# A change to a kernel

A Trainium2 kernel in raw Bass. Each change is traced through the code before it is run; then its result is given, and at the end why.

## The inputs

From the reference program:

~~~python
D_MODEL = 1024
BATCH = 1
SEQ = 256
DEPTH = 2
DEC_BATCH = 8
DEC_SEQ = 1
PAST_LEN = 1024
PAGE_SIZE = 128
N_A_LAYERS = DEPTH // 2
N_B_LAYERS = DEPTH - N_A_LAYERS
CHUNK = 128
D_SGU = 2 * D_MODEL
SGU_GROUPS = 8
SGU_GROUP_DIM = D_SGU // SGU_GROUPS
N_HEADS = 16
QK_NOPE_DIM = 128
QK_ROPE_DIM = 64
V_HEAD_DIM = 128
Q_LORA_RANK = 384
KV_LORA_RANK = 256
ROPE_THETA = 10000.0
D_FF = -(-8 * D_MODEL // (3 * 256)) * 256
ATTN_SCALE = (QK_NOPE_DIM + QK_ROPE_DIM) ** -0.5
EPS = 1e-6
Q_BLOCK = 128
kernel_name = "yoco_chunk_sgu_mla_decoder_step"
_drawn_inputs = setup_inputs
def setup_inputs(seed: int = 0) -> dict:
    key = jax.random.key(seed)
    ks = jax.random.split(key, 26)
    f32 = jnp.float32
    def w(k, shape, fan_in):
        return jax.random.normal(k, shape, f32) * fan_in ** -0.5
    def gain(k, shape):
        return 1.0 + 0.05 * jax.random.normal(k, shape, f32)
    n_pages = PAST_LEN // PAGE_SIZE
    n_used = DEC_BATCH * n_pages
    n_phys = n_used + max(1, n_used // 4)
    perm = jax.random.permutation(ks[3], n_phys)[:n_used]
    page_table = perm.reshape(DEC_BATCH, n_pages).astype(jnp.int32)
    return {
        "x_prompt": jax.random.normal(ks[0], (BATCH, SEQ, D_MODEL), f32),
        "x_sample": jax.random.normal(ks[1], (DEC_BATCH, DEC_SEQ, D_MODEL), f32),
        "cache_kv_latent": jax.random.normal(ks[2], (n_phys, PAGE_SIZE, KV_LORA_RANK), f32),
        "cache_k_rope": jax.random.normal(ks[4], (n_phys, PAGE_SIZE, QK_ROPE_DIM), f32),
        "page_table": page_table,
        "norm_mix": gain(ks[5], (DEPTH, D_MODEL)),
        "sgu_w_in": w(ks[6], (N_A_LAYERS, D_MODEL, 2 * D_SGU), D_MODEL),
        "sgu_v_norm": gain(ks[7], (N_A_LAYERS, D_SGU)),
        "sgu_w_s": 0.5 * w(ks[8], (N_A_LAYERS, SGU_GROUPS, CHUNK, CHUNK), CHUNK),
        "sgu_b_s": 1.0 + 0.1 * jax.random.normal(ks[9], (N_A_LAYERS, SGU_GROUPS, CHUNK), f32),
        "sgu_w_out": w(ks[10], (N_A_LAYERS, D_SGU, D_MODEL), D_SGU),
        "norm_ffn": gain(ks[11], (DEPTH, D_MODEL)),
        "ffn_w_in": w(ks[12], (DEPTH, D_MODEL, 2 * D_FF), D_MODEL),
        "ffn_w_out": w(ks[13], (DEPTH, D_FF, D_MODEL), D_FF),
        "kv_norm": gain(ks[14], (D_MODEL,)),
        "w_dkv": w(ks[15], (D_MODEL, KV_LORA_RANK + QK_ROPE_DIM), D_MODEL),
        "kv_latent_norm": gain(ks[16], (KV_LORA_RANK,)),
        "w_uk": w(ks[17], (KV_LORA_RANK, N_HEADS, QK_NOPE_DIM), KV_LORA_RANK),
        "w_uv": w(ks[18], (KV_LORA_RANK, N_HEADS, V_HEAD_DIM), KV_LORA_RANK),
        "w_dq": w(ks[19], (N_B_LAYERS, D_MODEL, Q_LORA_RANK), D_MODEL),
        "q_norm": gain(ks[20], (N_B_LAYERS, Q_LORA_RANK)),
        "w_uq": w(ks[21], (N_B_LAYERS, Q_LORA_RANK, N_HEADS * (QK_NOPE_DIM + QK_ROPE_DIM)), Q_LORA_RANK),
        "w_o": w(ks[22], (N_B_LAYERS, N_HEADS * V_HEAD_DIM, D_MODEL), N_HEADS * V_HEAD_DIM),
        "final_norm": gain(ks[23], (D_MODEL,)),
    }
def setup_inputs(seed=0):
    import zlib
    import numpy as np
    out = dict(_drawn_inputs(seed))
    spreads = {}
    factors = {'q_norm': 8.0}
    for name, (base, spread) in spreads.items():
        noise = np.random.default_rng([zlib.crc32(name.encode()), seed]).standard_normal(out[name].shape)
        drawn = base * np.exp(spread * noise) if base else spread * noise
        out[name] = __import__('jax').numpy.asarray(drawn.astype(out[name].dtype))
    for name, factor in factors.items():
        out[name] = (out[name] * factor).astype(out[name].dtype)
    return out
~~~

## The kernel

This version passes the check below. Parts that the changes do not touch are left out, as marked.

~~~python
from contextlib import ExitStack
import numpy as np
import concourse.bass as bass
from concourse import mybir
F32 = mybir.dt.float32
F32R = mybir.dt.float32r
I32 = mybir.dt.int32
ACT = mybir.ActivationFunctionType
ALU = mybir.AluOpType
AX = mybir.AxisListType.X
P = 128
D = 1024
NP_, NS = 256, 8
T = NP_ + NS
# ... lines 15 to 17 left out
GROUPS = 8
FF = 2816
KF = FF // P
H = 16
PAIRS = H // 2
LAT, ROPE, NOPE = 256, 64, 128
KL = LAT // P
# ... lines 25 to 31 stand in the diff
PAST = 1024
THETA = 10000.0
BLK = 8
SLAB = BLK * P
RING = 4
AHEAD = 3
BANKS = 4
FO = 3
STAGES = {}
_s = _n = 0
for _name, _chunks, _slabs in (("v", KS, KS), ("u", KS, KS), ("so", KD, 2 * KD), ("fi0", 2 * KF, 2 * KF),
                               ("fo0", KD, FO * KD), ("dq", KQ, KQ), ("kv", 4, 4), ("hd", 8 * PAIRS, 2 * PAIRS),
# ... lines 44 to 48 left out
NORMS = [("mix0", D, KD), ("v", DS, KS), ("ffn0", D, KD), ("mix1", D, KD), ("q", QR, KQ), ("lat", LAT, KL),
# ... lines 50 to 53 left out
STEPS = 5
def wait(eng, sem, c, i=0, k=0):
    if isinstance(i, int):
        if c + k * i > 0:
# ... lines 58 to 64 stand in the diff
            return c.enter_context(nc.sbuf_tensor(name, shape, dt))
        def sem(name):
            return ctx.enter_context(nc.semaphore(name))
        ps = ctx.enter_context(nc.psum_tensor("ps", [P, 8, 512], F32))
# ... lines 69 to 74 left out
        ident = sb("ident", [P, P])
        ones = sb("ones", [P, P])
        Ra = sb("Ra", [P, T])
        Rb = sb("Rb", [P, T])
        Rc = sb("Rc", [P, T])
        ms = sb("ms", [P, T])
        yr = sb("yr", [P, T])
        yy = sb("yy", [P, T])
        acc = sb("acc", [P, T])
        sq = sb("sq", [P, 2, T])
        tt = sb("tt", [P, 3, T])
# ... lines 86 to 88 left out
        gl = sb("gl", [P, KL, 1])
        gq = sb("gq", [P, KQ, 1])
        tab = sb("tab", [1, NS * PAGES], I32)
        G = {"mix0": 0, "mix1": 1, "ffn0": 2, "ffn1": 3, "kv": 4, "final": 5}
# ... lines 93 to 99 stand in the diff
            wshi = sb("wshi", [P, GROUPS, P], F32R, a)
            wslo = sb("wslo", [P, GROUPS, P], F32R, a)
            bsb = sb("bsb", [P, GROUPS, P], c=a)
            ws00 = sb("ws00", [P, GROUPS, 1], c=a)
            vn = sb("vn", [P, 2, NP_], c=a)
            vs = sb("vs", [P, KS, NS], c=a)
# ... lines 106 to 112 left out
        with ExitStack() as f:
# ... lines 114 to 116 left out
        uvhi = sb("uvhi", [P, H * KL, P], F32R)
        uvlo = sb("uvlo", [P, H * KL, P], F32R)
        cT = sb("cT", [P, KL, T])
        kr = sb("kr", [P, T])
# ... lines 121 to 130 stand in the diff
        rih = sb("rih", [P, 2, 2])
        ohi = sb("ohi", [P, H, T], F32R)
        olo = sb("olo", [P, H, T], F32R)
# ... lines 134 to 140 stand in the diff
            with ExitStack() as b1:
                uvraw = sb("uvraw", [P, H * KL, P], c=b1)
            with ExitStack() as b2:
                qnhi = sb("qnhi", [P, 2, T], F32R, b2)
                qnlo = sb("qnlo", [P, 2, T], F32R, b2)
                qrhi = sb("qrhi", [P, T], F32R, b2)
# ... lines 147 to 174 stand in the diff
        psum_read = sem("psum_read")
        sq_done, acc_done, sum_done, root_done, norm_step, rms_ready = map(
            sem, ("sq_done", "acc_done", "sum_done", "root_done", "norm_step", "rms_ready"))
        xhi_done, xlo_done = map(sem, ("xhi_done", "xlo_done"))
        gelu_done, wshi_done, wslo_done, vn_done, vs_done, vt_done, vthi_done, vtlo_done = map(
            sem, ("gelu_done", "wshi_done", "wslo_done", "vn_done", "vs_done", "vt_done", "vthi_done", "vtlo_done"))
        mix_done, mixr_done, mbs_done, gt_done, ghi_done, glo_done = map(
            sem, ("mix_done", "mixr_done", "mbs_done", "gt_done", "ghi_done", "glo_done"))
        silu_done, act_done, ahi_done, alo_done = map(sem, ("silu_done", "act_done", "ahi_done", "alo_done"))
        cqhi_done, cqlo_done, rope_step, kr_done, krz_done, krhi_done, krlo_done = map(
            sem, ("cqhi_done", "cqlo_done", "rope_step", "kr_done", "krz_done", "krhi_done", "krlo_done"))
        c_done, cthi_done, ctlo_done, cn_done, cnhi_done, cnlo_done, cns_done, rcs_done, uvhi_done, uvlo_done = map(
            sem, ("c_done", "cthi_done", "ctlo_done", "cn_done", "cnhi_done", "cnlo_done", "cns_done", "rcs_done",
                  "uvhi_done", "uvlo_done"))
        q_done, qnhi_done, qnlo_done, qr_done, qrhi_done, qrlo_done, qlhi_done, qs_done = map(
            sem, ("q_done", "qnhi_done", "qnlo_done", "qr_done", "qrhi_done", "qrlo_done", "qlhi_done", "qs_done"))
        sc_done, sm_done, max_done, nm_done, exp_done, ri_done, pn_done, pt_done, pthi_done, ptlo_done = map(
            sem, ("sc_done", "sm_done", "max_done", "nm_done", "exp_done", "ri_done", "pn_done", "pt_done",
# ... lines 193 to 211 stand in the diff
            sp.dma_start(h[:], xT.rearrange("(k p) t -> p k t", p=P)).then_inc(h_in, 16)
            sp.dma_start(gn[:].rearrange("p g k o -> p (g k o)"), gains).then_inc(gains_in, 16)
            def load(c, i=0, k=0):
                wait(sp, lo_ready, c - RING + 1, i, k)
                sp.dma_start(raw[:, c % RING, :], w_stream[i * k + c if k else c]).then_inc(raw_ready[c % RING], 16)
            for c in range(RING):
                load(c)
            sp.dma_start(tab[:], table).then_inc(tab_in, 16)
            first = (STAGES["wo"][0] + AHEAD + RING) // RING
            with sp.Fori(1, first) as i:
                for c in range(RING):
                    load(c, i, RING)
            done = first * RING
            for c in range(done, STAGES["wo"][0] + AHEAD + RING):
# ... lines 226 to 243 stand in the diff
            with sp.Fori(0, (SLABS - done) // RING) as i:
                for c in range(RING):
                    load(done + c, i, RING)
            for c in range(done + (SLABS - done) // RING * RING, SLABS):
                load(c)
            for m in range(0, KD, 2):
                sp.wait_ge(y_done, m + 2)
                sp.dma_start(y_out[:, m:m + 2, :], h[:, m:m + 2, :]).then_inc(y_saved, 16)
            sp.wait_ge(y_saved, 16 * KD // 2)
        @block.gpsimd
        def _(pool):
            pool.dma_start(gv[:].rearrange("p k o -> p (k o)"), v_gain).then_inc(sgu_in, 16)
# ... lines 256 to 260 left out
            pool.dma_start(gl[:].rearrange("p k o -> p (k o)"), lat_gain).then_inc(rope_in, 16)
            pool.dma_start(gq[:].rearrange("p k o -> p (k o)"), q_gain).then_inc(rope_in, 16)
            pool.memset(ones[:], 1.0).then_inc(const_done, 1)
            pool.memset(eps[:], EPS).then_inc(const_done, 1)
            pool.memset(ident[:], 0.0).then_inc(const_done, 1)
            pool.memset(mask[:], 0.0).then_inc(const_done, 1)
            pool.memset(masks[:], 0.0).then_inc(const_done, 1)
            pool.wait_ge(const_done, 5)
            pool.affine_select(out=ident[:], in_=ident[:], compare_op=ALU.not_equal, fill=1.0, base=0,
                               pattern=[[-1, P]], channel_multiplier=1).then_inc(const_done, 1)
            for at in (0, 2 * P):
                pool.affine_select(out=mask[:, at:at + P], in_=mask[:, at:at + P], compare_op=ALU.is_ge, fill=NEG,
# ... lines 273 to 279 stand in the diff
                               pattern=[[0, GROUPS], [1, P]], channel_multiplier=-1).then_inc(wsm_done, 1)
            pool.wait_ge(vs_done, KS)
            pool.dma_start(v_out, vs[:]).then_inc(v_saved, 16)
            wait(pool, slab_used, STAGES["dq"][0])
            pool.dma_start(uvraw[:], w_uv).then_inc(uv_in, 16)
            pool.wait_ge(c_done, KL)
# ... lines 286 to 291 stand in the diff
        def _(act):
            def split(c, i=0, k=0):
                if isinstance(i, int) and c + k * i >= SLABS:
# ... lines 295 to 297 left out
                act.activation(whi[:, c % RING, :], raw[:, c % RING, :], ACT.Copy).then_inc(hi_ready, 1)
            def square(q, m, src, i=0, k=0):
                wait(act, acc_done, ACC0[q] + m - 1, i, k)
                act.activation(sq[:, m % 2, :], src, ACT.Square).then_inc(sq_done, 1)
            def root(name):
# ... lines 303 to 305 left out
                act.activation(yr[:], ps[:, 4, 0:T], ACT.Sqrt, bias=eps[:, 0:1],
                               scale=1.0 / NORMS[q][1]).then_inc(root_done, 1)
            def prepare(name, m, i=0, k=0):
                at = i * k + m if k else m
# ... lines 310 to 312 left out
                act.activation(xhi[:, at, :], h[:, at, :], ACT.Copy,
                               scale=gn[:, G[name], at, :]).then_inc(xhi_done, 1)
                if name == "mix1":
                    act.activation(x2hi[:, at, :], h[:, at, :], ACT.Copy,
                                   scale=gn[:, G["kv"], at, :]).then_inc(xhi_done, 1)
# ... lines 318 to 420 left out
            def pair(p, i=0, k=0, q=True, back=True):
                hd = lambda e: 2 * p + e
                n = HD_N + 8 * p
                if back:
                    for e in range(2):
                        wait(act, nm_done, hd(e) - 1, i, 2 * k)
                        for part, (lo, hi_) in enumerate(((0, P), (P, 3 * P))):
                            act.activation(pr[:, e, lo:hi_], pr[:, e, lo:hi_], ACT.Exp, bias=nmh[:, e, part:part + 1],
                                           accum_out=rsh[:, e, part:part + 1]).then_inc(exp_done, 1)
# ... lines 430 to 456 left out
                if back:
                    for e in range(2):
                        wait(act, uv_done, hd(e) - 1, i, 2 * k)
                        act.activation(ohi[:, i * (2 * k) + (hd(e) - 2) if k else hd(e) - 2, 0:NP_], ps[:, 6 + e, 0:NP_],
                                       ACT.Copy).then_inc(ohi_done, 1)
            act.wait_ge(cn_done, 2)
            act.activation(cNhi[:].rearrange("p a b -> p (a b)"), ps[:, 6, :], ACT.Copy).then_inc(cnhi_done, 1)
            act.wait_ge(uv_in, 16)
            act.activation(uvhi[:], uvraw[:], ACT.Copy).then_inc(uvhi_done, 1)
            pair(0, back=False)
            pair(1)
            with act.Fori(0, PAIRS // 2 - 1) as i:
# ... lines 469 to 494 stand in the diff
            residual("wo", "ffn1", 2, 4, KD)
            ffn_in(1)
            residual("fo1", "final", FO, 4, KD)
            root("final")
        @block.vector
        def _(dve):
            def lo_of(out, full, hi):
                return dve.tensor_tensor(out, full, hi.bitcast(F32), ALU.subtract)
            def split(c, i=0, k=0):
                if isinstance(i, int) and c + k * i >= SLABS:
# ... lines 505 to 528 left out
            def prepare(name, m, i=0, k=0):
                at = i * k + m if k else m
# ... lines 531 to 612 left out
            def residual(stage, name, per, unroll):
                s0, n0 = STAGES[stage]
                def chunk(m, i, k):
                    at = i * k + m if k else m
# ... lines 617 to 661 left out
            for d in range(KQ):
                dve.wait_ge(slab_used, s0 + d + 1)
                scaled(tt[:, d, :], n0 + d, Ra)
# ... lines 665 to 667 left out
                dve.scalar_tensor_tensor(out=cqlo[:, d, :], in0=tt[:, d, :], scalar=gq[:, d, :],
                                         in1=cqhi[:, d, :].bitcast(F32), op0=ALU.mult,
                                         op1=ALU.subtract).then_inc(cqlo_done, 1)
            s0, n0 = STAGES["kv"]
            for e in range(2):
# ... lines 673 to 679 stand in the diff
                    scaled(cT[:, e, :], n0 + e, Ra)
                    split(s0 + e + AHEAD)
                    if e == 0:
                        inverse_root("q", Rb)
                    add_square(NQ["lat"], e)
                else:
                    scaled(tt[:, e - KL, :], n0 + e, Ra)
                    split(s0 + e + AHEAD)
            dve.wait_ge(psum_read, n0 + 4)
            dve.tensor_tensor(tt[:, 0, :], tt[:, 0, :], cosb[:], ALU.mult).then_inc(rope_step, 1)
            dve.tensor_tensor(tt[:, 1, :], tt[:, 1, :], sinb[:], ALU.mult).then_inc(rope_step, 1)
# ... lines 691 to 712 left out
            def pair(p, i=0, k=0, q=True, back=True):
                hd = lambda e: 2 * p + e
# ... lines 715 to 733 left out
                if q:
                    split(HD_S + 2 * p + AHEAD, i, 2 * k)
                    for e in range(2):
                        wait(dve, q_done, 6 * p + e + 1, i, 6 * k)
                        scaled(tt[:, e, :], n + e, Rb)
                    for e in range(2):
                        wait(dve, qnhi_done, hd(e) + 1, i, 2 * k)
                        lo_of(qnlo[:, e, :], tt[:, e, :], qnhi[:, e, :]).then_inc(qnlo_done, 1)
                    wait(dve, q_done, 6 * p + 3, i, 6 * k)
                    scaled(tt[:, 2, :], n + 2, ms)
                    wait(dve, q_done, 6 * p + 4, i, 6 * k)
                    scaled(sq[:, 0, :], n + 3, yy)
                    wait(dve, psum_read, n + 4, i, 8 * k)
                    dve.tensor_tensor(sq[:, 1, :], tt[:, 2, :], sq[:, 0, :], ALU.add).then_inc(qr_done, 1)
# ... lines 748 to 754 stand in the diff
                        wait(dve, pthi_done, hd(e) - 1, i, 2 * k)
                        lo_of(ptlo[:, e, :], ps[:, 6 + e, 0:3 * P], pthi[:, e, :]).then_inc(ptlo_done, 1)
                if q:
                    for e in range(2):
                        for c in range(KL):
                            bank = (n + 4 + 2 * e + c) % BANKS
                            wait(dve, qlhi_done, 4 * p + 2 * e + c + 1, i, 4 * k)
                            dve.tensor_copy(qsl[:, c, :, i * (2 * k) + hd(e) if k else hd(e)],
                                            ps[:, bank, NP_:T]).then_inc(qs_done, 1)
                            lo_of(qllo[:, e, c, :], ps[:, bank, 0:T], qlhi[:, e, c, :]).then_inc(psum_read, 1)
                if back:
                    for e in range(2):
                        wait(dve, olhi_done, hd(e) - 1, i, 2 * k)
                        lo_of(ollo[:, e].rearrange("p c k -> p (c k)"), ps[:, 6 + e, :],
# ... lines 769 to 771 left out
                if back:
                    for e in range(2):
                        wait(dve, ohi_done, hd(e) - 1, i, 2 * k)
                        at = i * (2 * k) + (hd(e) - 2) if k else hd(e) - 2
                        lo_of(olo[:, at, 0:NP_], ps[:, 6 + e, 0:NP_], ohi[:, at, 0:NP_]).then_inc(olo_done, 1)
            pair(0, back=False)
            pair(1)
            with dve.Fori(0, PAIRS // 2 - 1) as i:
# ... lines 780 to 829 stand in the diff
            residual("wo", "ffn1", 2, 4)
            ffn_in(1)
            residual("fo1", "final", FO, 4)
            inverse_root("final", Ra)
            for m in range(KD):
                dve.scalar_tensor_tensor(out=h[:, m, :], in0=h[:, m, :], scalar=gn[:, G["final"], m, :], in1=Ra[:],
                                         op0=ALU.mult, op1=ALU.mult).then_inc(y_done, 1)
        @block.tensor
        def _(pe):
# ... lines 839 to 842 left out
            def main(c, n, blocks, rhs, i=0, ks=0, kn=0, ready=None):
                wait(pe, psum_read, n - BANKS + 1, i, kn)
                out = ps[:, n % BANKS, 0:T]
                for b in range(blocks):
# ... lines 847 to 852 left out
                    last = passes(out, whi[:, s % RING, w], wlo[:, s % RING, w], *rhs(b), b == 0, b == blocks - 1)
# ... lines 854 to 871 left out
            def mix(u_, i):
                slot = u_ % 2
# ... lines 874 to 876 left out
                for a in range(2):
                    last = passes(ps[:, 7, a * P:a * P + P], vthi[:, slot, a, :], vtlo[:, slot, a, :],
                                  wshi[:, g, :], wslo[:, g, :], True, True)
                last.then_inc(mix_done, 1)
            def u_chunk(u_, i):
                first = isinstance(i, int) and u_ == 0
# ... lines 883 to 956 left out
            def scores(p, i=0, k=0):
                wait(pe, qrlo_done, p + 1, i, k)
                for e in range(2):
                    wait(pe, psum_read, HD_N + 8 * p + 6 + 2 * e, i, 8 * k)
                    wait(pe, sm_done, 2 * p + e - 1, i, 2 * k)
                    for lo, width, q0 in ((0, P, 0), (P, 2 * P, P)):
# ... lines 963 to 967 left out
                        last = passes(out, qrhi[:, qs], qrlo[:, qs], krzhi[:, e, 0:width], krzlo[:, e, 0:width],
                                      False, True)
                    last.then_inc(sc_done, 1)
            def turn(p, i=0, k=0):
                for e in range(2):
                    hd = 2 * p - 2 + e
                    wait(pe, pn_done, 2 * hd + 2, i, 4 * k)
                    wait(pe, olo_done, hd - 1, i, 2 * k)
                    for b in range(3):
                        last = pe.transpose(ps[:, 6 + e, b * P:b * P + P], pr[:, e, b * P:b * P + P], ident[:])
                    last.then_inc(pt_done, 1)
            def attend(p, i=0, k=0):
                for e in range(2):
                    wait(pe, ptlo_done, 2 * p - 1 + e, i, 2 * k)
                    for c in range(KL):
# ... lines 983 to 985 left out
                        last = passes(ps[:, 6 + e, c * NP_ + P:(c + 1) * NP_], cNhi[:, 1, w], cNlo[:, 1, w],
# ... lines 987 to 989 left out
            for kb in range(2):
                for c in range(KL):
                    last = pe.transpose(ps[:, 6, kb * LAT + c * P:kb * LAT + c * P + P], cT[:, c, kb * P:kb * P + P], ident[:])
            last.then_inc(cn_done, 1)
            for c in range(KL):
                last = pe.transpose(ps[0:NS, 7, c * P:c * P + P], cT[:, c, NP_:T], ident[:])
            last.then_inc(cn_done, 1)
            pe.wait_ge(cqlo_done, KQ)
            def out_of_latent(p, i=0, k=0):
                for e in range(2):
                    hd = 2 * p - 2 + e
                    wait(pe, ollo_done, hd + 1, i, 2 * k)
                    for c in range(KL):
                        last = passes(ps[:, 6 + e, 0:NP_], uvhi[:, 2 * hd + c, :], uvlo[:, 2 * hd + c, :],
# ... lines 1004 to 1013 left out
            for p in range(1, PAIRS):
# ... lines 1015 to 1018 left out
                scores(p)
                out_of_latent(p)
            turn(PAIRS)
# ... lines 1022 to 1085 stand in the diff
                    last = passes(ps[:, 0, hd * NS:hd * NS + NS], uvhi[:, 2 * hd + c, :], uvlo[:, 2 * hd + c, :],
                                  olshi[:, c, hd, :], olslo[:, c, hd, :], c == 0, c == KL - 1)
            last.then_inc(uvs_done, 1)
            pe.wait_ge(olos_done, 1)
# ... lines 1090 to 1092 left out
def _slabs(w, per_chunk):
    K, M = w.shape
    w = w.reshape(K // P, P, M // P, P).transpose(2, 0, 1, 3)
# ... lines 1096 to 1099 left out
def _rope_columns(w):
    half = ROPE // 2
    return w, np.concatenate([w[..., half:], w[..., :half]], axis=-1)
def kernel(**inputs):
# ... lines 1104 to 1128 left out
    w_stream = np.concatenate(parts, axis=0)
    assert w_stream.shape[0] == SLABS
    rows = lambda g: np.ascontiguousarray(g.reshape(-1, P).T)
    gains = np.stack([x["norm_mix"][0], x["norm_mix"][1], x["norm_ffn"][0], x["norm_ffn"][1], x["kv_norm"],
# ... lines 1133 to 1136 left out
    cos, sin = np.cos(angle).astype(f32), np.sin(angle).astype(f32)
    arrays = {
        "xT": np.concatenate([x["x_prompt"].reshape(NP_, D), x["x_sample"].reshape(NS, D)]).T,
        "w_stream": w_stream,
        "w_uv": x["w_uv"].reshape(KL, P, H, P).transpose(1, 2, 0, 3).reshape(P, H * KL, P),
        "gains": gains.reshape(6, KD, P).transpose(2, 0, 1).reshape(P, 6 * KD),
        "v_gain": rows(x["sgu_v_norm"][0]),
        "lat_gain": rows(x["kv_latent_norm"]),
        "q_gain": rows(x["q_norm"][0]),
        "wsT": x["sgu_w_s"][0].transpose(2, 0, 1),
        "ws00_in": np.broadcast_to(x["sgu_w_s"][0][:, 0, 0], (P, GROUPS)),
# ... lines 1148 to 1154 stand in the diff
    outs = {"y_out": (P, KD, T), "c_out": (P, KL, T), "kr_out": (ROPE, T), "v_out": (P, KS, NS)}
    nc = bacc.Bacc("TRN2", target_bir_lowering=False, num_devices=1)
    args = [nc.dram_tensor(k, a.shape, mybir.dt.from_np(a.dtype), kind="ExternalInput").ap() for k, a in arrays.items()]
    args += [nc.dram_tensor(k, shape, F32, kind="ExternalOutput").ap() for k, shape in outs.items()]
    build(nc, *args)
    r = run(nc, [arrays], core_ids=[0]).results[0]
    def tokens(a):
        return np.ascontiguousarray(a.transpose(2, 1, 0).reshape(a.shape[2], -1))
    y, c, v = tokens(r["y_out"]), tokens(r["c_out"]), tokens(r["v_out"])
    krot = np.ascontiguousarray(r["kr_out"].T)
    return (y[:NP_][None], y[NP_:][:, None], c[:NP_][None], krot[:NP_][None], c[NP_:][:, None], krot[NP_:][:, None],
            v[None, :, None])
~~~

## The check

Each version is built for the chip and then run in the instruction-level simulator with its race detector on. The run must end, and the outputs must be finite and agree with the reference within bounds. A version can fail by a data race, a semaphore race, a deadlock, NaN or inf, wrong values, a read of memory that it has not written, or a refusal by the build. The simulator fills memory that was never written with NaN and refuses most reads of bytes that still belong to an earlier tile.

## Change 1, to the kernel above

~~~diff
--- before.py
+++ after.py
@@ -25,7 +25,8 @@
 QR = 384
 KQ = QR // P
 PAGES, PHYS = 8, 80
-ROW = LAT + ROPE
+KEYT = LAT + ROPE
+HALF = PAGES // 2
 SCALE = float((NOPE + ROPE) ** -0.5)
 EPS = 1e-6
 NEG = -3.0e38
@@ -58,7 +59,7 @@
             eng.wait_ge(sem, c + k * i)
     else:
         eng.wait_ge(sem, i * k + c if k else c)
-def build(nc, xT, w_stream, w_uv, gains, v_gain, lat_gain, q_gain, wsT, ws00_in, bs, cosT, sinT, cache, table,
+def build(nc, xT, w_stream, w_uv, gains, v_gain, lat_gain, q_gain, wsT, ws00_in, bs, cosT, sinT, keysT, rows, table,
           y_out, c_out, kr_out, v_out):
     with ExitStack() as ctx:
         def sb(name, shape, dt=F32, c=ctx):
@@ -93,7 +94,7 @@
         cosb = sb("cosb", [P, T])
         sinb = sb("sinb", [P, T])
         mask = sb("mask", [P, 3 * P])
-        masks = sb("masks", [NS, NS, H])
+        masks = sb("masks", [H, NS, NS])
         with ExitStack() as a:
             v = sb("v", [P, KS, T], c=a)
             wsraw = sb("wsraw", [P, GROUPS, P], c=a)
@@ -121,10 +122,12 @@
         cThi = sb("cThi", [P, KL, NP_], F32R)
         cTlo = sb("cTlo", [P, KL, NP_], F32R)
         cNs = sb("cNs", [NS, LAT])
-        cNhi = sb("cNhi", [P, 2, LAT], F32R)
-        cNlo = sb("cNlo", [P, 2, LAT], F32R)
-        krzhi = sb("krzhi", [P, 2, NP_], F32R)
-        krzlo = sb("krzlo", [P, 2, NP_], F32R)
+        with ExitStack() as n:
+            cNhi = sb("cNhi", [P, 2, LAT], F32R, n)
+            cNlo = sb("cNlo", [P, 2, LAT], F32R, n)
+            krzhi = sb("krzhi", [P, 2, NP_], F32R, n)
+            krzlo = sb("krzlo", [P, 2, NP_], F32R, n)
+        rows0 = sb("rows0", [P, PAGES, LAT])
         mxh = sb("mxh", [P, 2, 2])
         nmh = sb("nmh", [P, 2, 2])
         rsh = sb("rsh", [P, 2, 2])
@@ -134,7 +137,7 @@
         x2hi = ohi[:, 0:KD, :]
         x2lo = olo[:, 0:KD, :]
         qsl = sb("qsl", [P, KL, NS, H])
-        qsr = sb("qsr", [P, NS, H])
+        qsr = sb("qsr", [P, 2, NS, H])
         with ExitStack() as b:
             cqhi = sb("cqhi", [P, KQ, T], F32R, b)
             cqlo = sb("cqlo", [P, KQ, T], F32R, b)
@@ -147,28 +150,38 @@
                 qrlo = sb("qrlo", [P, T], F32R, b2)
                 qlhi = sb("qlhi", [P, 2, KL, T], F32R, b2)
                 qllo = sb("qllo", [P, 2, KL, T], F32R, b2)
+                b2_end = sb("b2_end", [P, 1], c=b2)
                 pr = sb("pr", [P, 2, 3 * P], c=b2)
         pthi = xhi[:, 4:7, :].rearrange("p a b -> p (a b)")[:, 0:6 * P].rearrange("p (e k) -> p e k", e=2)
         ptlo = xlo[:, 4:7, :].rearrange("p a b -> p (a b)")[:, 0:6 * P].rearrange("p (e k) -> p e k", e=2)
         olhi = xhi[:, 0:4, :].rearrange("p a b -> p (a b)")[:, 0:8 * P].rearrange("p (e c k) -> p e c k", e=2, c=KL)
         ollo = xlo[:, 0:4, :].rearrange("p a b -> p (a b)")[:, 0:8 * P].rearrange("p (e c k) -> p e c k", e=2, c=KL)
-        NPG = PAGES + 1
-        page = sb("page", [P, 2, PAGES, ROW])
-        pgL = sb("pgL", [P, PAGES, KL, P])
-        pgR = sb("pgR", [ROPE, PAGES, P])
-        ss = sb("ss", [P, NPG, H])
-        pp = sb("pp", [P, NPG, H])
-        pm = sb("pm", [P, H])
-        psm = sb("psm", [P, H])
-        mxc = sb("mxc", [H, 1])
-        dg = sb("dg", [H, H])
-        ri = sb("ri", [P, H])
-        ols = tt[:, 0:1, 0:KL * H * NS].rearrange("p a (c h s) -> p (a c) h s", c=KL, h=H)
+        kt = sb("kt", [P, 2, PAGES, KEYT])
+        pr_end = sb("pr_end", [P, 2 * 3 * P + P // 2])
+        rows1 = sb("rows1", [P, PAGES, LAT])
+        row_of = (rows0, rows1)
+        qf = sb("qf", [P, 2, 4, H])
+        nm = sb("nm", [H, 2, 1])
+        rs = sb("rs", [H, 2, 3])
+        rt = sb("rt", [H, 1])
+        ri = sb("ri", [H, 2, 1])
+        mxs = sb("mxs", [H, 1])
+        mxn = sb("mxn", [H, NS, 1])
+        nsc = sb("nsc", [H, NS, NS])
+        probs = (sq[0:H].rearrange("p a t -> p (a t)")[:, 0:HALF * P],
+                 tt[0:H].rearrange("p a t -> p (a t)")[:, 0:HALF * P])
+        probs_new = tt[0:H].rearrange("p a t -> p (a t)")[:, HALF * P:HALF * P + NS]
+        pT = yr[:, 0:PAGES * H].rearrange("p (g h) -> p g h", g=PAGES)
+        pT_new = yr[0:NS, PAGES * H:(PAGES + 1) * H]
+        os_ = (ms[0:H, 0:LAT], yy[0:H, 0:LAT])
+        ns_row = tt[0:NS, 2, 0:NS * H]
+        ols = Rc[:, 0:NS * KL * H].rearrange("p (s x) -> p s x", s=NS)
         olshi = xhi[:, 7:8, 0:KL * H * NS].rearrange("p a (c h s) -> p (a c) h s", c=KL, h=H)
         olslo = xlo[:, 7:8, 0:KL * H * NS].rearrange("p a (c h s) -> p (a c) h s", c=KL, h=H)
         raw_ready = [sem(f"raw_ready{r}") for r in range(RING)]
         h_in, gains_in, sgu_in, rope_in, uv_in, tab_in = map(sem, ("h_in", "gains_in", "sgu_in", "rope_in", "uv_in", "tab_in"))
-        page_ready = [sem(f"page_ready{r}") for r in range(2)]
+        keys_ready = [sem(f"keys_ready{r}") for r in range(2)]
+        rows_ready = [sem(f"rows_ready{r}") for r in range(2)]
         v_saved, ckr_saved, y_saved = map(sem, ("v_saved", "ckr_saved", "y_saved"))
         const_done, wsm_done = map(sem, ("const_done", "wsm_done"))
         hi_ready, lo_ready, slab_used = map(sem, ("hi_ready", "lo_ready", "slab_used"))
@@ -193,19 +206,19 @@
                   "pthi_done", "ptlo_done"))
         pv_done, olhi_done, ollo_done, uv_done, ohi_done, olo_done = map(
             sem, ("pv_done", "olhi_done", "ollo_done", "uv_done", "ohi_done", "olo_done"))
-        tr_done, ev_act, ev_dve, ssc_done, ssr_done, pm_done, mxt_done, mxc_done, dg_done, mxb_done = map(
-            sem, ("tr_done", "ev_act", "ev_dve", "ssc_done", "ssr_done", "pm_done", "mxt_done", "mxc_done",
-                  "dg_done", "mxb_done"))
-        sub_done, sexp_done, psm_done, ssum_done, sri_done, spv_done, ols_done, olshi_done, olslo_done = map(
-            sem, ("sub_done", "sexp_done", "psm_done", "ssum_done", "sri_done", "spv_done", "ols_done", "olshi_done",
-                  "olslo_done"))
+        snT_done, snr_done, snt_done, nsc_done, mxn_done, qsr_done, qf_done = map(
+            sem, ("snT_done", "snr_done", "snt_done", "nsc_done", "mxn_done", "qsr_done", "qf_done"))
+        ssc_done, mxs_done, snm_done, sexp_done, srt_done, sri_done, spt_done, ptc_done, spv_done, os_done = map(
+            sem, ("ssc_done", "mxs_done", "snm_done", "sexp_done", "srt_done", "sri_done", "spt_done", "ptc_done",
+                  "spv_done", "os_done"))
+        olt_done, ols_done, olshi_done, olslo_done = map(sem, ("olt_done", "ols_done", "olshi_done", "olslo_done"))
         uvs_done, ohis_done, olos_done, y_done = map(sem, ("uvs_done", "ohis_done", "olos_done", "y_done"))
         X0 = {"mix0": 0, "ffn0": KD, "mix1": 2 * KD, "ffn1": 4 * KD}
         HD_S, HD_N = STAGES["hd"]
-        def turned(b):
-            if b < 4:
-                return (pgL[:, 2 * b:2 * b + 2].rearrange("p a c k -> p (a c k)"), ps[:, b, :])
-            return (pgR[:, 4 * (b - 4):4 * (b - 4) + 4].rearrange("p a k -> p (a k)"), ps[0:ROPE, b, :])
+        def pages_of(e, t, i, out, source, ready):
+            for g in range(PAGES):
+                at = e.value_load(tab[0:1, bass.ds(i * (2 * PAGES) + (t * PAGES + g), 1)], min_val=0, max_val=PHYS - 1)
+                e.dma_start(out[:, g, :], source[at]).then_inc(ready, 16)
         block = ctx.enter_context(nc.Block())
         @block.sync
         def _(sp):
@@ -226,18 +239,15 @@
                 load(c)
             done = STAGES["wo"][0] + AHEAD + RING
             sp.wait_ge(tab_in, 16)
-            wait(sp, olo_done, H)
-            def load_pages(t, i):
-                wait(sp, spv_done, t - 1, i, 2)
-                for g in range(PAGES):
-                    at = sp.value_load(tab[0:1, bass.ds(i * (2 * PAGES) + (t * PAGES + g), 1)],
-                                       min_val=0, max_val=PHYS - 1)
-                    sp.dma_start(page[:, t, g, :], cache[at]).then_inc(page_ready[t], 16)
+            sp.wait_ge(sc_done, H)
+            def load_keys(t, i):
+                wait(sp, ssc_done, t - 1, i, 2)
+                pages_of(sp, t, i, kt[:, t], keysT, keys_ready[t])
             for t in range(2):
-                load_pages(t, 0)
+                load_keys(t, 0)
             with sp.Fori(1, NS // 2) as i:
                 for t in range(2):
-                    load_pages(t, i)
+                    load_keys(t, i)
             while done % RING:
                 load(done)
                 done += 1
@@ -273,7 +283,7 @@
                                    base=0, pattern=[[-1, P]], channel_multiplier=1).then_inc(const_done, 1)
             for sign in (1, -1):
                 pool.affine_select(out=masks[:], in_=masks[:], compare_op=ALU.is_ge, fill=NEG, base=0,
-                                   pattern=[[-sign, NS], [0, H]], channel_multiplier=sign).then_inc(const_done, 1)
+                                   pattern=[[-sign, NS], [sign, NS]], channel_multiplier=0).then_inc(const_done, 1)
                 pool.wait_ge(const_done, 9 if sign == 1 else 10)
             pool.wait_ge(sgu_in, 64)
             pool.affine_select(out=wsraw[:], in_=wsraw[:], compare_op=ALU.is_ge, fill=0.0, base=0,
@@ -286,6 +296,16 @@
             pool.dma_start(c_out, cT[:]).then_inc(ckr_saved, 16)
             pool.wait_ge(kr_done, 1)
             pool.dma_start(kr_out, kr[0:ROPE, :]).then_inc(ckr_saved, 16)
+            pool.wait_ge(tab_in, 16)
+            def load_rows(t, i):
+                wait(pool, spv_done, t - 1, i, 2)
+                pages_of(pool, t, i, row_of[t], rows, rows_ready[t])
+            pool.wait_ge(pv_done, H)
+            for t in range(2):
+                load_rows(t, 0)
+            with pool.Fori(1, NS // 2) as i:
+                for t in range(2):
+                    load_rows(t, i)
             pool.wait_ge(v_saved, 16)
             pool.wait_ge(ckr_saved, 32)
         @block.scalar
@@ -469,26 +489,29 @@
                 for p in (2, 3):
                     pair(p, i, 2)
             pair(PAIRS, q=False)
-            def sample(t, i, new=True, back=True):
-                if new:
-                    for b in (0, 2, 4):
-                        wait(act, tr_done, 6 * t + b + 1, i, 12)
-                        evacuate(act, b).then_inc(ev_act, 1)
-                if back:
-                    wait(act, sub_done, t, i, 2)
-                    wait(act, spv_done, t - 1, i, 2)
-                    act.activation(pp[:], ss[:], ACT.Exp).then_inc(sexp_done, 1)
-            def evacuate(e, b):
-                out, src = turned(b)
-                return e.activation(out, src, ACT.Copy)
+            def exponentials(t, i):
+                wait(act, snm_done, t + 1, i, 2)
+                wait(act, spt_done, t, i, 2)
+                for half in range(2):
+                    act.activation(probs[half], ps[0:H, 2 * t + half, :], ACT.Exp, bias=nm[:, t, :], scale=SCALE,
+                                   accum_out=rs[:, t, half:half + 1]).then_inc(sexp_done, 1)
+                act.activation(probs_new, nsc[:, i * 2 + t, :], ACT.Exp, bias=nm[:, t, :], scale=SCALE,
+                               accum_out=rs[:, t, 2:3]).then_inc(sexp_done, 1)
+            def take_out(t, i):
+                o = t % 2
+                wait(act, olt_done, t + 1, i, 2)
+                act.activation(ols[:, i * 2 + t, :], ps[:, 7, o * KL * H:(o + 1) * KL * H],
+                               ACT.Copy).then_inc(ols_done, 1)
             for t in range(2):
-                sample(t, 0, back=t > 0)
+                exponentials(t, 0)
             with act.Fori(1, NS // 2) as i:
                 for t in range(2):
-                    sample(t, i)
-            sample(NS, 0, new=False)
+                    exponentials(t, i)
+                    take_out(t - 2, i)
+            take_out(NS - 2, 0)
+            take_out(NS - 1, 0)
             act.wait_ge(ols_done, NS)
-            act.activation(olshi, ols, ACT.Copy).then_inc(olshi_done, 1)
+            act.activation(olshi, ols.rearrange("p s (c h) -> p c h s", c=KL), ACT.Copy).then_inc(olshi_done, 1)
             act.wait_ge(uvs_done, 1)
             act.activation(ohi[:, :, NP_:T], ps[:, 0, 0:H * NS].rearrange("p (a b) -> p a b", a=H),
                            ACT.Copy).then_inc(ohis_done, 1)
@@ -673,7 +696,7 @@
                 other = slice(64 * (1 - e), 64 * (1 - e) + 64)
                 dve.memset(krzhi[other, e, :].bitcast(F32), 0.0).then_inc(krz_done, 1)
                 dve.memset(krzlo[other, e, :].bitcast(F32), 0.0).then_inc(krz_done, 1)
-            dve.memset(qsr[ROPE:P], 0.0).then_inc(qs_done, 1)
+            dve.memset(qsr[ROPE:P, 0], 0.0).then_inc(qs_done, 1)
             for e in range(4):
                 dve.wait_ge(slab_used, s0 + e + 1)
                 if e < KL:
@@ -748,7 +771,7 @@
                     wait(dve, qrhi_done, p + 1, i, k)
                     lo_of(qrlo[:], sq[:, 1, :], qrhi[:]).then_inc(qrlo_done, 1)
                     for e in range(2):
-                        dve.tensor_copy(qsr[0:ROPE, :, i * (2 * k) + hd(e) if k else hd(e)],
+                        dve.tensor_copy(qsr[0:ROPE, 0, :, i * (2 * k) + hd(e) if k else hd(e)],
                                         sq[64 * e:64 * e + 64, 1, NP_:T]).then_inc(qs_done, 1)
                 if back:
                     for e in range(2):
@@ -780,50 +803,58 @@
                 for p in (2, 3):
                     pair(p, i, 2)
             pair(PAIRS, q=False)
-            dve.memset(ss[:, PAGES, :], NEG).then_inc(ssr_done, 1)
-            dve.wait_ge(ssr_done, 1)
-            def sample(t, i, new=True, back=True):
-                if new:
-                    for b in (1, 3, 5):
-                        wait(dve, tr_done, 6 * t + b + 1, i, 12)
-                        out, src = turned(b)
-                        dve.tensor_copy(out, src).then_inc(ev_dve, 1)
-                if back:
-                    wait(dve, mxt_done, t, i, 2)
-                    dve.tensor_reduce(mxc[:], ps[0:H, 7, 0:P], AX, ALU.max).then_inc(mxc_done, 1)
-                    wait(dve, mxc_done, t, i, 2)
-                    dve.tensor_scalar(dg[:], ident[0:H, 0:H], mxc[:, 0:1], None, ALU.mult).then_inc(dg_done, 1)
-                    wait(dve, mxb_done, t, i, 2)
-                    dve.tensor_tensor(ss[:], ss[:], ps[:, 7, P:P + H].unsqueeze(1).broadcast_to([P, NPG, H]),
-                                      ALU.subtract).then_inc(sub_done, 1)
-                    wait(dve, sexp_done, t, i, 2)
-                    dve.tensor_reduce(psm[:], pp[:].rearrange("p g a -> p a g"), AX, ALU.add).then_inc(psm_done, 1)
-                    wait(dve, ssum_done, t, i, 2)
-                    dve.reciprocal(ri[:], ps[:, 7, P + H:P + 2 * H]).then_inc(sri_done, 1)
-                    wait(dve, sri_done, t, i, 2)
-                    wait(dve, spv_done, t, i, 2)
-                    dve.tensor_tensor(ols[:, :, :, i * 2 + t - 1],
-                                      ps[:, 6, 256:256 + KL * H].rearrange("p (c a) -> p c a", c=KL),
-                                      ri[:].unsqueeze(1).broadcast_to([P, KL, H]), ALU.mult).then_inc(ols_done, 1)
-                if new:
-                    wait(dve, ssc_done, t + 1, i, 2)
-                    if back:
-                        dve.memset(ss[:, PAGES, :], NEG).then_inc(ssr_done, 1)
-                        wait(dve, ssr_done, 3 * t + 1, i, 6)
-                    dve.tensor_scalar(ss[:, 0:PAGES, :].rearrange("p g a -> p (g a)"), ps[:, 6, 0:PAGES * H], SCALE, None,
-                                      ALU.mult).then_inc(ssr_done, 1)
-                    dve.scalar_tensor_tensor(out=ss[0:NS, PAGES, :], in0=ps[0:NS, 6, PAGES * H:NPG * H], scalar=SCALE,
-                                             in1=masks[:, i * 2 + t, :], op0=ALU.mult, op1=ALU.add).then_inc(ssr_done, 1)
-                    wait(dve, ssr_done, 3 * t + 3, i, 6)
-                    dve.tensor_reduce(pm[:], ss[:].rearrange("p g a -> p a g"), AX, ALU.max).then_inc(pm_done, 1)
-            for t in range(2):
-                sample(t, 0, back=t > 0)
+            dve.wait_ge(qs_done, 6 * PAIRS + 1)
+            dve.memset(qsr[0:ROPE, 1], 0.0).then_inc(qsr_done, 1)
+            dve.tensor_copy(qsr[ROPE:P, 1], qsr[0:ROPE, 0]).then_inc(qsr_done, 1)
+            dve.wait_ge(snT_done, 1)
+            dve.tensor_copy(ns_row, ps[0:NS, 4, 0:NS * H]).then_inc(snr_done, 1)
+            dve.wait_ge(snt_done, 1)
+            dve.tensor_tensor(nsc[:].rearrange("p a b -> p (a b)"), ps[0:H, 5, 0:NS * NS],
+                              masks[:].rearrange("p a b -> p (a b)"), ALU.add).then_inc(nsc_done, 1)
+            dve.wait_ge(nsc_done, 1)
+            dve.tensor_reduce(mxn[:].rearrange("p a b -> p (a b)"), nsc[:], AX, ALU.max).then_inc(mxn_done, 1)
+            dve.wait_ge(mxn_done, 1)
+            dve.wait_ge(qsr_done, 2)
+            def queries_of(t, i):
+                wait(dve, ssc_done, t - 1, i, 2)
+                at = i * 2 + t
+                dve.tensor_copy(qf[:, t, 0:KL, :], qsl[:, :, at, :]).then_inc(qf_done, 1)
+                dve.tensor_copy(qf[:, t, KL:4, :], qsr[:, :, at, :]).then_inc(qf_done, 1)
+            def maximum(t, i):
+                o = t % 2
+                wait(dve, ssc_done, t + 1, i, 2)
+                dve.tensor_reduce(mxs[:], ps[0:H, 2 * o:2 * o + 2, :].rearrange("p b k -> p (b k)"), AX,
+                                  ALU.max).then_inc(mxs_done, 1)
+                wait(dve, mxs_done, t + 1, i, 2)
+                dve.tensor_scalar(nm[:, o, :], mxs[:], mxn[:, i * 2 + t, :], -SCALE, ALU.max, ALU.mult).then_inc(snm_done, 1)
+            def rest(t, i):
+                o = t % 2
+                wait(dve, spt_done, t + 1, i, 2)
+                wait(dve, spv_done, t, i, 2)
+                dve.tensor_copy(pT, ps[:, 5, 0:PAGES * H].rearrange("p (g h) -> p g h", g=PAGES)).then_inc(ptc_done, 1)
+                dve.tensor_copy(pT_new, ps[0:NS, 5, PAGES * H:(PAGES + 1) * H]).then_inc(ptc_done, 1)
+                dve.tensor_reduce(rt[:], rs[:, o, :], AX, ALU.add).then_inc(srt_done, 1)
+                wait(dve, srt_done, t + 1, i, 2)
+                dve.reciprocal(ri[:, o, :], rt[:]).then_inc(sri_done, 1)
+                wait(dve, sri_done, t + 1, i, 2)
+                wait(dve, spv_done, t + 1, i, 2)
+                dve.tensor_scalar(os_[o], ps[0:H, 6, o * LAT:(o + 1) * LAT], ri[:, o, :], None,
+                                  ALU.mult).then_inc(os_done, 1)
+            queries_of(0, 0)
+            queries_of(1, 0)
+            maximum(0, 0)
             with dve.Fori(1, NS // 2) as i:
-                for t in range(2):
-                    sample(t, i)
-            sample(NS, 0, new=False)
+                queries_of(0, i)
+                maximum(-1, i)
+                rest(-2, i)
+                queries_of(1, i)
+                maximum(0, i)
+                rest(-1, i)
+            maximum(NS - 1, 0)
+            rest(NS - 2, 0)
+            rest(NS - 1, 0)
             dve.wait_ge(olshi_done, 1)
-            lo_of(olslo, ols, olshi).then_inc(olslo_done, 1)
+            lo_of(olslo, ols.rearrange("p s (c h) -> p c h s", c=KL), olshi).then_inc(olslo_done, 1)
             dve.wait_ge(ohis_done, 1)
             lo_of(olo[:, :, NP_:T], ps[:, 0, 0:H * NS].rearrange("p (a b) -> p a b", a=H),
                   ohi[:, :, NP_:T]).then_inc(olos_done, 1)
@@ -1022,64 +1053,68 @@
             attend(PAIRS)
             out_of_latent(PAIRS)
             pe.wait_ge(qs_done, 6 * PAIRS + 1)
-            def turn_pages(t, i, slot):
-                wait(pe, page_ready[slot], 16 * PAGES * (t // 2 + 1), i, 16 * PAGES)
-                wait(pe, ev_act, 3 * t, i, 6)
-                wait(pe, ev_dve, 3 * t, i, 6)
-                for b in range(4):
-                    for z in range(4):
-                        last = pe.transpose(ps[:, b, z * P:z * P + P],
-                                            page[:, slot, 2 * b + z // 2, z % 2 * P:z % 2 * P + P], ident[:])
-                    last.then_inc(tr_done, 1)
+            new = slice(NP_, T)
+            for c in range(KL):
+                pe.matmul(ps[0:NS, 4, 0:NS * H], cT[:, c, new], qsl[:, c].rearrange("p s h -> p (s h)"), start=c == 0,
+                          stop=False)
+            pe.matmul(ps[0:NS, 4, 0:NS * H], kr[:, new], qsr[:, 0].rearrange("p s h -> p (s h)"), start=False,
+                      stop=True).then_inc(snT_done, 1)
+            pe.wait_ge(snr_done, 1)
+            for s in range(NS):
+                last = pe.transpose(ps[0:H, 5, s * NS:(s + 1) * NS], ns_row[:, s * H:(s + 1) * H], ident[0:NS, 0:NS])
+            last.then_inc(snt_done, 1)
+            def sample_scores(t, i):
+                wait(pe, qf_done, 2 * t + 2, i, 4)
+                wait(pe, keys_ready[t], 16 * PAGES, i, 16 * PAGES)
+                wait(pe, sexp_done, 3 * t - 3, i, 6)
                 for b in range(2):
-                    for z in range(4):
-                        last = pe.matmul(ps[0:ROPE, 4 + b, z * P:z * P + P], page[:, slot, 4 * b + z, LAT:ROW], ident[:],
-                                         start=True, stop=True)
-                    last.then_inc(tr_done, 1)
-            def sample_scores(t, i):
-                s = i * 2 + t
-                wait(pe, ev_act, 3 * t + 3, i, 6)
-                wait(pe, ev_dve, 3 * t + 3, i, 6)
-                wait(pe, ols_done, t - 1, i, 2)
-                wait(pe, pm_done, t, i, 2)
+                    g = slice(HALF * b, HALF * b + HALF)
+                    out = ps[0:H, 2 * t + b, :].rearrange("p (g k) -> p g k", g=HALF)
+                    for c in range(KL):
+                        pe.matmul(out, qf[:, t, c, :], kt[:, t, g, c * P:(c + 1) * P], start=c == 0, stop=False)
+                    for z in range(2):
+                        last = pe.matmul(out[:, :, z * ROPE:(z + 1) * ROPE], qf[:, t, KL + z, :], kt[:, t, g, LAT:KEYT],
+                                         start=False, stop=z == 1)
+                last.then_inc(ssc_done, 1)
+            def turn_probs(t, i):
+                wait(pe, sexp_done, 3 * t + 3, i, 6)
+                if isinstance(i, int) and t == 0:
+                    pe.wait_ge(nsc_done, 1)
+                wait(pe, ptc_done, 2 * t, i, 4)
                 for g in range(PAGES):
-                    out = ps[:, 6, g * H:g * H + H]
-                    for c in range(KL):
-                        pe.matmul(out, pgL[:, g, c, :], qsl[:, c, s, :], start=c == 0, stop=False)
-                    pe.matmul(out, pgR[:, g, :], qsr[0:ROPE, s, :], start=False, stop=True)
-                out = ps[0:NS, 6, PAGES * H:NPG * H]
+                    pe.transpose(ps[:, 5, g * H:(g + 1) * H], probs[g // HALF][:, g % HALF * P:(g % HALF + 1) * P],
+                                 ident[0:H, 0:H])
+                pe.transpose(ps[0:NS, 5, PAGES * H:(PAGES + 1) * H], probs_new, ident[0:H, 0:H]).then_inc(spt_done, 1)
+            def sample_attend(t, i):
+                o = t % 2
+                wait(pe, rows_ready[o], 16 * PAGES * (t // 2 + 1), i, 16 * PAGES)
+                wait(pe, ptc_done, 2 * t + 2, i, 4)
+                wait(pe, os_done, t - 1, i, 2)
+                out = ps[0:H, 6, o * LAT:(o + 1) * LAT]
+                for g in range(PAGES):
+                    pe.matmul(out, pT[:, g, :], row_of[o][:, g, :], start=g == 0, stop=False)
+                pe.matmul(out, pT_new, cNs[:], start=False, stop=True).then_inc(spv_done, 1)
+            def turn_out(t, i):
+                wait(pe, os_done, t + 1, i, 2)
                 for c in range(KL):
-                    pe.matmul(out, cT[:, c, NP_:T], qsl[:, c, s, :], start=c == 0, stop=False)
-                pe.matmul(out, kr[:, NP_:T], qsr[:, s, :], start=False, stop=True).then_inc(ssc_done, 1)
-            def sample_max(t, i):
-                wait(pe, pm_done, t, i, 2)
-                pe.transpose(ps[0:H, 7, 0:P], pm[:], ident[:]).then_inc(mxt_done, 1)
-                wait(pe, dg_done, t, i, 2)
-                pe.matmul(ps[:, 7, P:P + H], ones[0:H, :], dg[:], start=True, stop=True).then_inc(mxb_done, 1)
-            def sample_attend(t, i, slot):
-                wait(pe, psm_done, t, i, 2)
-                pe.matmul(ps[:, 7, P + H:P + 2 * H], ones[:], psm[:], start=True, stop=True).then_inc(ssum_done, 1)
-                for c in range(KL):
-                    out = ps[:, 6, 256 + c * H:256 + c * H + H]
-                    w = slice(c * P, c * P + P)
-                    for g in range(PAGES):
-                        pe.matmul(out, page[:, slot, g, w], pp[:, g, :], start=g == 0, stop=False)
-                    last = pe.matmul(out, cNs[:, w], pp[0:NS, PAGES, :], start=False, stop=True)
-                last.then_inc(spv_done, 1)
-            def sample(t, i, back=True):
-                turn_pages(t, i, t % 2)
-                if back:
-                    sample_max(t, i)
-                sample_scores(t, i)
-                if back:
-                    sample_attend(t, i, (t - 1) % 2)
-            for t in range(2):
-                sample(t, 0, back=t > 0)
+                    at = (t % 2 * KL + c) * H
+                    last = pe.transpose(ps[:, 7, at:at + H], os_[t % 2][:, c * P:(c + 1) * P], ident[0:H, 0:H])
+                last.then_inc(olt_done, 1)
+            sample_scores(0, 0)
+            sample_scores(1, 0)
+            turn_probs(0, 0)
+            sample_attend(0, 0)
             with pe.Fori(1, NS // 2) as i:
                 for t in range(2):
-                    sample(t, i)
-            sample_max(NS, 0)
-            sample_attend(NS, 0, 1)
+                    sample_scores(t, i)
+                    turn_probs(t - 1, i)
+                    turn_out(t - 2, i)
+                    sample_attend(t - 1, i)
+            turn_probs(NS - 1, 0)
+            turn_out(NS - 2, 0)
+            sample_attend(NS - 1, 0)
+            pe.wait_ge(ols_done, NS - 2)
+            turn_out(NS - 1, 0)
             pe.wait_ge(olslo_done, 1)
             for hd in range(H):
                 for c in range(KL):
@@ -1148,7 +1183,10 @@
         "bs": np.broadcast_to(x["sgu_b_s"][0].reshape(-1), (P, GROUPS * P)),
         "cosT": np.concatenate([cos] * 4),
         "sinT": np.concatenate([-sin, sin] * 2),
-        "cache": np.concatenate([x["cache_kv_latent"], x["cache_k_rope"]], axis=-1),
+        "keysT": np.concatenate(
+            [x["cache_kv_latent"].reshape(PHYS, P, KL, P).transpose(0, 3, 2, 1).reshape(PHYS, P, LAT),
+             x["cache_k_rope"].reshape(PHYS, 2, P // 2, ROPE).transpose(0, 1, 3, 2).reshape(PHYS, P, ROPE)], axis=-1),
+        "rows": x["cache_kv_latent"],
         "table": x["page_table"].reshape(1, NS * PAGES),
     }
     arrays = {k: np.ascontiguousarray(a) for k, a in arrays.items()}
~~~

### Trace

1. Hunks in order.
- Constants: `ROW` becomes `KEYT` = 320, and `HALF` = 4 is added.
- `build` takes `keysT, rows` in place of `cache`.
- `masks` becomes [16, 8, 8].
- `cNhi`…`krzlo` go into a closed stack, and `rows0` follows.
- `qsr` gains an axis. `b2_end` is added.
- `page`, `pgL`, `pgR`, `ss` and `pp` give way to `kt`, `pr_end`, `rows1`, `qf`, the small statistics, and views of `sq`, `tt`, `yr`, `ms`, `yy`, `Rc`.
- Semaphores are replaced. Sync loads keys after `sc_done` 16; gpsimd loads rows after `pv_done` 16.
- ACT gets `exponentials` and `take_out`. DVE gets `queries_of`, `maximum` and `rest`. PE gets new sample functions on banks 0-7.
- The host adds `keysT` and `rows`.

2. Does `rows0` cover exactly dead bytes? It is 8·256·4 = 8192 B. The four closed tensors are 2048 B each, so also 8192. `krzhi/lo` are read in `scores` and `cNhi/lo` in `attend`. Gpsimd waits `pv_done, H` first, and matmuls complete in program order. The `pv_done` increment is in a left-out line; one per head fits the count. `cNs` lies outside the stack and stays live.

3. Does `kt` touch live bytes? From the start of `b`: cq* end at 6336, qn* at 10560, qr* at 12672, ql* at 21120, then `b2_end`, then `pr` from 21124 or later. `kt` is 20480 B and stops inside `qllo`, short of `pr`. `sc_done` rises once per head, so 16 means all scores have read the q buffers. `uvraw` was consumed before b2 was filled.

4. `pr_end` is 832·4 = 3328 B, so `rows1` starts at 23808, while `pr` ends at 24196 or beyond. They overlap. `rows1` is filled only after `pv_done` 16, and `turn` read `pr` before `attend`, so the overlap is harmless. Space: 34.2 KB of old buffers become about 32.9 KB, plus 512 B for `qsr` and minus 256 B for `masks`; the total shrinks.

5. Host layout. A latent key row is d, with column c·128+key, matching `kt[:, t, g, c * P:(c + 1) * P]`. A rope row is z·64+r, with column key in half z. For z=0, `qsr[:, 0]` has zeros in 64:128. For z=1, `qsr[0:ROPE, 1]` is zero and the copy fills the upper half. The DVE waits `qs_done` 49 (6·8+1) before copying, and `qsr_done` 2 before `queries_of`. The values are right.

6. New-token scores. The bank 4 row is token j and the column s·16+h; the transposes give `nsc[h, s, j]`. The mask tests are sign·(j−s) ≥ 0 for both signs, leaving only j = s. NEG·SCALE is about −2e37, finite, and exp gives 0. `ns_row` is tt flat 528:656, `probs_new` 512:520 and `probs[1]` 0:512, all disjoint. `probs[0]` needs 512 of 528, `pT` and `pT_new` need 144 of 264, and `ols` needs 256 of 264.

7. Scores by hand. Sample 0 waits qf 2 and keys 128; sample 1 waits qf 4. At i=1, t=0 the waits are qf 6, keys 256 and sexp 3, so the exponentials of sample 0 have left banks 0-1. At i=3, t=1 they are qf 16, keys 512 and sexp 18. Key reload waits `ssc_done` 1 for sample 2, after PE has finished reading slot 0.

8. Can PE and DVE wait on each other? PE stops in `sample_attend(0, 0)` for `ptc_done` 2. DVE at i=1 does `queries_of(0)` (ssc 1), `maximum(-1)` (ssc 2), then `rest(-2)` with spt 1 and spv 0; it copies pT, so PE proceeds. A middle trip, i=2, t=0: `turn_probs(3)` needs sexp 12 and ptc 6, from `rest(2)`. The tail of the loop: `sample_attend(6)` needs ptc 14, from `rest(NS - 2, 0)`, which follows `maximum(7)` with ssc 8, already issued. `turn_out(7)` needs ols 6, and `take_out(5)` needs olt 6, from loop trip 3. Nothing cycles.

9. Buffer reuse.
- `probs`: ACT waits spt s before overwriting.
- `pT`: DVE waits spv s.
- `os_[o]`: written after spv s+1, and PE issued `turn_out(s-1)` before that attend.
- `rs`: exp s waits snm s+1, and DVE did `rest(s-2)` before `maximum(s)`.
- `nm`: covered by sexp 3s−3 behind ssc s+1.
- Rows: index 1 waits i·128 = 128, index 7 waits 512.

10. Bank handover. Bank 6 last held prompt output, and the removed `olo_done` wait on sync ordered it. Now `sample_attend(0)` waits `ptc_done` 2, issued by DVE after its last `olo` instruction, and DVE is FIFO. Bank 5: the first turn waits `nsc_done` 1. Banks 0-3: `scores` already waited the last `psum_read`.

11. Bank 7 within samples. Does `turn_out(s)` overwrite what `take_out(s-2)` reads? At s=2, PE passed `turn_probs(3)` on sexp 12, and ACT runs `take_out(0)` before exponentials of sample 3, so the bytes are safe. At s=7 no later exponential exists, and `pe.wait_ge(ols_done, NS - 2)` closes it.

12. Other half of bank 7: `take_out(1)` comes right after exponentials of 3, and `turn_out(2)` after `turn_probs(3)`. Their columns are 32:64 and 0:32, disjoint, but the bank and partitions are the same, and no semaphore orders them. The Trainium skill's PSUM page says such a pair collides if simultaneous, even on disjoint columns. In time, one 32-column ACT copy starts at the signal that also releases nine PE transposes, which come before `turn_out`. The copy is probably finished, but nothing guarantees it. At s=7 the order against `take_out(6)` is likewise unenforced, with `sample_attend(7)` and `rest(7)` between.

13. Bank 6: attend s waits ptc 2s+2 from `rest(s)`, after DVE's read of sample s−1, so PE never writes beside that read. Banks 0-3 alternate in pairs by sample. Starts in bank 6 or 7 clear bits of finished groups only.

14. Legality. Score outputs are exactly one bank of 512. Transposes of [16,128] use a 16×16 identity. No gpsimd or DMA operand is in PSUM. The `ols` view [P,2,16,8] matches `olshi`.

15. Weighing: values, waits and aliasing close. The riskiest access is `turn_out` writing bank 7; its bytes are closed by the sexp chain and by `ols_done, NS - 2`. The remaining risk is the bank-level overlap of step 12, which would be reported as B if the detector judges whole banks without regard to time. The likelier forecast is a pass, held with moderate confidence.

Verdict before the run: it passes the check (chance of passing: 66 in 100).

### Result

The version failed with a data race.

~~~text
RaceCondition: Single-core race (core 0)
WRITE(mxs) without proper synchronization with prior op READ(mxs) which is DVE instruction #870, but this WRITE is only synchronized with DVE instructions through #869.
Prior Instruction I-4432 : DVE TensorScalarPtr wait:S[mxs_done]>=1 out=[dt.float32@nm_set:[[2, 16], [1, 1]]] in=[dt.float32@mxs_set:[[1, 16], [1, 1]], dt.float32@mxn_set:[[8, 16], [1, 1]], -0.07216878364870322] op0=AluOpType.max reverse0=False op1=AluOpType.mult reverse1=False apply_transpose=False is_tensor_scalar_addr=False is_scalar_tensor_tensor=False is_tensor_tensor_scan=False negate_second_output=False  update:S[snm_done]++1
Current Instruction I-4454 : DVE TensorReduce wait:S[ssc_done]>=R[DVE_tmp_4438] out=[dt.float32@mxs_set:[[1, 16], [1, 1]]] in=[dt.float32@ps_set+1024:[[4096, 16], [1, 1024]]] op=AluOpType.max axis=AxisListType.X  update:S[mxs_done]++1
~~~

## Trying a fix

The message sets a TensorReduce writing `mxs`, I-4454, against DVE instruction #870, the TensorScalarPtr I-4432 that reads `mxs`; the write is synchronized only through #869. The prior line's `mxs_done` >= 1 is sample 0. The current line reads `ps` from +1024, bank 2, under a register wait, which is `maximum(-1, i)`, sample 1 at i = 1. Change 1 gave `mxs` one slot. `maximum` waits for `ssc_done` before the reduce, but `sample_scores(1, 0)` does not depend on sample 0's `snm_done`, and DVE order alone is no completion. Later samples' scores wait on exponentials two samples back. One cure: the reduce waits until t earlier `snm_done` increments have landed. `rt`, `ri`, `nm`, `qf` and `pT` have ordered reuse.

~~~diff
--- before.py
+++ after.py
@@ -824,4 +824,5 @@
                 o = t % 2
                 wait(dve, ssc_done, t + 1, i, 2)
+                wait(dve, snm_done, t, i, 2)
                 dve.tensor_reduce(mxs[:], ps[0:H, 2 * o:2 * o + 2, :].rearrange("p b k -> p (b k)"), AX,
                                   ALU.max).then_inc(mxs_done, 1)
~~~

Before sample s overwrites `mxs`, DVE now waits for s increments of `snm_done`, all from instructions it has already issued, so the read is complete and no deadlock can arise. Sample 0 waits for 0; in the loop the count is 2i-1 or 2i, and the tail waits for 7. No space changes. The remaining risk is a fault hidden behind this early stop, above all the unordered halves of bank 7 in step 12. Chance of passing: 77 in 100.

The patched version failed with a data race.

~~~text
PsumBankConflict: PSUM bank conflict (core 0): PE WRITE(ps) and the earlier Activation READ(ps) both use PSUM bank 7, partitions 0-31, and nothing orders them: the earlier instruction is Activation instruction #472 and engine PE is only synchronized with Activation instructions through #471. Two engines may not access one 2048-byte PSUM bank within the same 32-partition quadrant at the same time, reads included and whether or not their bytes overlap (here partitions 0-127 on Activation and 0-127 on PE): the bank is one single-ported RAM per partition and the hardware does not arbitrate. On trn2 the NEFF runs to completion and NRT reports TRAINIUM_NC_ERROR_TYPE_PSUM_COLLISION (NRT_EXEC_COMPLETED_WITH_ERR, code 1004), a colliding read can return corrupted data and a colliding Activation or DVE write is mostly dropped; measured for every pairing of a PE write, an Activation read or write and a DVE read or write in one block, clean across quadrants and across banks. Order the two with a semaphore wait, or put them on different banks. (neuron-cc's scheduler fences such pairs, in a pass co
~~~

### A second try, on top of the first

The run no longer reports `mxs`: the first fault is gone, and one it hid now shows. The message, cut at its end, sets a PE write to `ps` against ACT read #472, both in bank 7, partitions 0-31; PE is synchronized through ACT #471. Step 12 saw this hazard. Recounted, the first such pair is likely `take_out(0)` and `turn_out(1)`: PE's last relevant wait, `sexp_done` 9 in `turn_probs(2)`, covers sample 2's exponentials, and ACT issues `take_out(0)` directly after them. Change 1 put the two 32-column slots in one bank, so alternating them keeps bytes apart but not accesses. `turn_out` for sample s must therefore wait for s increments of `ols_done`, in every trip. The printed `NS - 2` wait is one short for sample 7.

~~~diff
--- before.py
+++ after.py
@@ -1098,4 +1098,5 @@
             def turn_out(t, i):
                 wait(pe, os_done, t + 1, i, 2)
+                wait(pe, ols_done, t, i, 2)
                 for c in range(KL):
                     at = (t % 2 * KL + c) * H
~~~

Sample s's transposes now follow `take_out(s-1)`, and `take_out(s)` already follows them, so bank 7 alternates. No cycle forms: `take_out(s-1)` needs the exponentials of sample s+1, already awaited by `turn_probs(s+1)`, and the earlier `turn_out(s-1)`. The tail waits for 6 and 7. Banks 0-3, 5 and 6 hand over through `sexp_done` and `ptc_done`. A later hidden fault or wrong values remain possible. Chance of passing: 81 in 100.

The patched version passed the check.

The passing run, which was not on a chip, confirms both waits together; the bank wait was never tested alone. The two waits remove both reported faults. It gives up any overlap of `turn_out` for sample s with `take_out(s-1)`. "must therefore wait" is too strong: the message also allows different banks. `pe.wait_ge(ols_done, NS - 2)` is now redundant, since `turn_out(NS - 1, 0)` waits for 7. The reason given for no cycle covers samples 1 to 6 only: sample 7 has no sample 8 after it, and `take_out(6)` needs only `turn_out(6)` and ACT's earlier instructions.

## Why change 1 failed

The deciding rule for `mxs`, that program order on DVE does not count as synchronization between two of its compute instructions, comes from the message. Before the change, the read of `mxc` signalled `dg_done`, PE waited for that before `mxb_done`, and DVE waited for `mxb_done` before the next sample's write.

The rule for the second fault is in its message and on the Trainium skill's PSUM page: two engines' accesses to one bank and quadrant need an order, whichever columns they use. Before the change, bank 7 passed between PE and DVE alone in these samples, through `pm_done`, `dg_done` and `psm_done`, each signalled after DVE's preceding read of the bank.

On a chip, harm from the `mxs` pair is unlikely (not run): the Trainium skill's TensorE page calls the VectorE queue strict FIFO, and two copies separate the pair. The VectorE page measures stale read-after-write, not this write-after-read.

The trace in hindsight. No step visited `mxs`. Step 9 listed `probs`, `pT`, `os_`, `rs`, `nm` and rows, then step 15 claimed that waits close. The unchecked assumption was that the DVE scratch needed no reuse wait. The printed `mxs = sb("mxs", [H, 1])` showed the gap: in the failing version DVE never waits on `snm_done`, the signal of the read.

Step 13's conclusion on bank 6 holds, and `os_done` gives the same order for every sample after the first: PE issues `turn_out` of sample s−1, which waits `os_done` s, before `sample_attend` of sample s, and that signal comes from the read of sample s−1 itself.

Step 12 correctly found that `turn_out(2)` and `take_out(1)` shared bank 7 unordered, but discounted it on timing. The second run reported a bank 7 conflict of this kind once `mxs` was mended, and the patched version orders every such pair through `ols_done`.

To carry over. When a change pipelines an engine's loop, list every scratch buffer that a later iteration overwrites, same-engine ones included, and find the semaphore wait, or on the same engine the explicit drain, that proves its last read finished before the next write. Do not let likely timing stand for an order between two engines' accesses to one quadrant of a PSUM bank.
